# A change to a kernel

A Trainium2 kernel in Tile. Each change is traced through the code before it is run; then its result is given, and at the end why.

## The inputs

From the reference program:

~~~python
D_MODEL = 1024
BATCH = 1
SEQ = 256
DEPTH = 1
SSM_GROUP = 16
SSM_STATE = 64
SSM_WIDTH = D_MODEL // 2
SSM_GROUPS = SSM_WIDTH // SSM_GROUP
HEAD_DIM = 64
N_HEADS = D_MODEL // HEAD_DIM
N_KV = N_HEADS // 4
HPG = N_HEADS // N_KV
ATTN_WIDTH = N_HEADS * HEAD_DIM
KV_WIDTH = N_KV * HEAD_DIM
CMP_BLOCK = 32
CMP_STRIDE = 16
CMP_HIDDEN = 4 * HEAD_DIM
SLC_BLOCK = 64
SLC_TOPK = 16
WINDOW = 512
Q_CHUNK = 64
FORCED_SCORE = 1e4
IN_WIDTH = ATTN_WIDTH + 6 * KV_WIDTH + 3 * N_HEADS + SSM_WIDTH + 2 * D_MODEL
N_GROUPS = 4
EXP_PER_GROUP = 8
N_EXPERTS = N_GROUPS * EXP_PER_GROUP
TOPK_IN_GROUP = 2
D_EXPERT = D_MODEL // 4
MOE_BLOCK = 128
EPS = 1e-6
NEG = -1e30
kernel_name = "hybrid_s5_nsa_hmoe_adaln"
~~~

The reference program's inputs, by name, type and shape:

~~~text
x: float32 [1, 256, 1024]
c: float32 [1, 1024]
ada_w: float32 [1, 1024, 6144]
ada_b: float32 [1, 6144]
norm1_g: float32 [1, 1024]
w_in: float32 [1, 1024, 5168]
ssm_lam_re: float32 [1, 32, 64]
ssm_lam_im: float32 [1, 32, 64]
ssm_log_dt: float32 [1, 32]
ssm_b_re: float32 [1, 32, 64, 16]
ssm_b_im: float32 [1, 32, 64, 16]
ssm_c_re: float32 [1, 32, 16, 64]
ssm_c_im: float32 [1, 32, 16, 64]
ssm_d: float32 [1, 32, 16]
ssm_w_glu: float32 [1, 512, 512]
ssm_w_o: float32 [1, 512, 1024]
nsa_cmp_pos: float32 [1, 2, 32, 64]
nsa_cmp_w1: float32 [1, 2, 2048, 256]
nsa_cmp_w2: float32 [1, 2, 256, 64]
nsa_w_o: float32 [1, 1024, 1024]
w_out: float32 [1, 1024, 1024]
norm2_g: float32 [1, 1024]
moe_w_group: float32 [1, 1024, 4]
moe_b_group: float32 [1, 4]
moe_w_expert: float32 [1, 1024, 32]
moe_b_expert: float32 [1, 32]
moe_w_gate: float32 [1, 32, 1024, 256]
moe_w_up: float32 [1, 32, 1024, 256]
moe_w_down: float32 [1, 32, 256, 1024]
final_g: float32 [1024]
~~~

## The kernel

This version passes the check below. Parts that the changes do not touch are left out, as marked.

~~~python
import math
from contextlib import ExitStack, nullcontext
import concourse.bass as bass
import concourse.tile as tile
from concourse import mybir
from concourse.bass import ds
from concourse._compat import with_exitstack
F32 = mybir.dt.float32
F32R = mybir.dt.float32r
BF16 = mybir.dt.bfloat16
AF = mybir.ActivationFunctionType
ALU = mybir.AluOpType
AX = mybir.AxisListType
PSUM = bass.MemoryType.PSUM
L = 256
D = 1024
EPS = 1e-6
NEG = -1e30
PI = math.pi
MAGIC = 12582912.0
GELU_C = math.sqrt(2.0 / math.pi)
CAP = 64
NE = 32
NW = 4
BLOCKS = [(e, 2, 64) for e in range(0, NW, 2)] + [(e, 4, 32) for e in range(NW, NE, 4)]
NA, NE_, ND, NF, NG = 5, 1, 3, 5, 3
POOL_LO = (("vs", 0), ("vs", 1), ("q1", 0))
_PK = {}
# ... lines 29 to 36 left out
NPK = _n
# ... lines 38 to 40 left out
WIN = ["ks", "kw", "vs", "vw", "q0", "q1", "q2", "q3",
       "ga0", "gs0", "ga1", "gs1", "ga2", "gs2", "ga3", "gs3"]
@with_exitstack
def hybrid(ctx: ExitStack, tc: tile.TileContext, A, out, dbg=None, stop=None):
    nc = tc.nc
    V, S, G, T = nc.vector, nc.scalar, nc.gpsimd, nc.tensor
    if dbg is None:
        def dbg(name, ap):
            return None
    def f32(ap):
        return ap.bitcast(F32)
    cp = ctx.enter_context(tc.tile_pool(name="cp", bufs=1))
    ringA = ctx.enter_context(tc.tile_pool(name="ringA", bufs=NA))
    rings = [ringA]
    turn = [0]
    def set_rings(pools):
        rings[:] = pools
        turn[0] = 0
    def room(name, e, shape, pool=None):
        if pool is None:
            pool = rings[turn[0] % len(rings)]
            turn[0] += 1
        t = pool.tile([128, 2048], F32, name=f"{name}{e}", tag="w")
        n = 1
        for s_ in shape:
            n *= s_
        v = t[:, :n]
        return v.rearrange("p (a b) -> p a b", a=shape[0]) if len(shape) == 2 else v
    class Late:
        def __init__(self, tag_):
            self.tag_ = tag_
        def tile(self, shape, dt, name, tag):
            return proj.tile(shape, dt, name=name, tag=self.tag_)
    def load(src, shape, name, pool=None):
        v = room(name, "", shape, pool)
        nc.sync.dma_start(v, src)
        return v
    prs = ctx.enter_context(ExitStack())
    proj = prs.enter_context(tc.tile_pool(name="proj", bufs=1))
    ssm_stack = ctx.enter_context(ExitStack())
    sp = ssm_stack.enter_context(tc.tile_pool(name="sp", bufs=1, side="right"))
    wps = ctx.enter_context(ExitStack())
    wp = wps.enter_context(tc.tile_pool(name="wp", bufs=1, side="right"))
    prep = ctx.enter_context(ExitStack())
    pp = prep.enter_context(tc.tile_pool(name="pp", bufs=1, side="right"))
    pas, pbs = ctx.enter_context(ExitStack()), ctx.enter_context(ExitStack())
    psa = pas.enter_context(tc.tile_pool(name="psa", bufs=1, space=PSUM, side="right"))
    psb = pbs.enter_context(tc.tile_pool(name="psb", bufs=1, space=PSUM))
    def bank(nm, tag):
        return (psa if tag in ("mm", "o") else psb).tile([128, 512], F32, name=nm, tag=tag, bufs={"mm": 2, "s": 3, "pt": 2, "o": 1}[tag])
    pk = cp.tile([128, NPK1], F32, name="pk")
    x = cp.tile([128, 2, D], F32, name="x")
    for b in range(2):
        nc.sync.dma_start(x[:, b], A["x"][b])
        if b == 0:
            nc.sync.dma_start(pk[:, 0:NPK0], A["pk"][:, 0:NPK0])
    pkb = pp.tile([128, 1024], F32, name="pkb")
    win = {}
    def load_win(nm):
        if nm not in win:
            win[nm] = load(A["win"][WIN.index(nm)], [8, 256], f"win_{nm}")
    ada1, slab = [], []
    for k in range(8):
        ada1.append(load(A["adat"][k], [8, 256], f"ada1_{k}"))
        if k == 1:
            nc.sync.dma_start(pkb, A["pk"][:, NPK1:NPK])
        if k == 6:
            nc.sync.dma_start(pk[:, NPK0:NPK1], A["pk"][:, NPK0:NPK1])
        if k % 2 == 0:
            two = room("slab", k, [2, 1024])
        nc.sync.dma_start(two[:, k % 2], A["w4"][k])
        slab.append(two[:, k % 2])
    rb = cp.tile([1, 36], F32, name="rb")
    nc.sync.dma_start(rb, A["rb"])
    def P(name):
        a, b = _PK[name]
        return pk[:, a:b] if b <= NPK1 else pkb[:, a - NPK1:b - NPK1]
    Vc = sp.tile([128, 16, 2, 160], F32, name="Vc")
    V.memset(Vc, 0.0)
    bw = pp.tile([128, 16, 2, 128], F32, name="bw")
    V.memset(bw, 0.0)
    ident = cp.tile([128, 128], F32, name="ident")
    G.memset(ident, 1.0)
    G.affine_select(out=ident, in_=ident, compare_op=ALU.is_equal, fill=0.0, base=0, pattern=[[-1, 128]], channel_multiplier=1)
    identb = cp.tile([128, 128], BF16, name="identb")
    V.tensor_copy(identb, ident)
    I32 = mybir.dt.int32
    itok = pp.tile([128, 128], I32, name="itok", tag="it")
    G.iota(itok, pattern=[[1, 4], [4, 32]], base=0, channel_multiplier=0)
    tk = pp.tile([128, 128], F32, name="tk")
    V.tensor_copy(tk, itok)
    iq = cp.tile([128, 1], I32, name="iq")
    G.iota(iq, pattern=[[0, 1]], base=0, channel_multiplier=4)
    tq = cp.tile([128, 1], F32, name="tq")
# ... lines 135 to 137 left out
    icmp = cp.tile([128, 16], I32, name="icmp")
    G.iota(icmp, pattern=[[16, 16]], base=31, channel_multiplier=0)
    cend = cp.tile([128, 16], F32, name="cend")
    V.tensor_copy(cend, icmp)
    mask0 = cp.tile([128, 272], BF16, name="mask0")
# ... lines 143 to 146 left out
    maskc1 = cp.tile([128, 16], BF16, name="maskc1")
    V.tensor_scalar(cend, cend, -128.0, None, op0=ALU.add)
    V.tensor_scalar(maskc1, cend, tq, NEG, op0=ALU.is_gt, op1=ALU.mult)
    V.memset(maskc1[:, 15:16], NEG)
    rowv = cp.tile([128, 1], F32, name="rowv")
    V.tensor_scalar(rowv, tq, 31.0, None, op0=ALU.is_ge)
    onesb = cp.tile([128, 128], BF16, name="onesb")
    V.memset(onesb, 1.0)
    ltri = cp.tile([128, 128], BF16, name="ltri")
    G.affine_select(out=ltri, in_=onesb, compare_op=ALU.is_gt, fill=0.0, base=0, pattern=[[1, 128]], channel_multiplier=-1)
    it1 = pp.tile([128, 256], I32, name="it1", tag="it")
    G.iota(it1, pattern=[[1, 256]], base=1, channel_multiplier=0)
    itok1 = cp.tile([128, 256], F32, name="itok1")
    V.tensor_copy(itok1, it1)
    desc = cp.tile([128, 8], F32, name="desc")
    V.tensor_scalar(desc, itok1[:, 0:8], -1.0, 9.0, op0=ALU.mult, op1=ALU.add)
    tok1 = cp.tile([128, 2, 2], F32, name="tok1")
    for b in range(2):
        V.tensor_scalar(tok1[:, b], tq.to_broadcast([128, 2]), 128.0 * b + 1.0, None, op0=ALU.add)
    def rsqrt1(o, last, part, pool, nm):
        v_ = pool.tile([128, 1], F32, name=nm + "v")
        h_ = pool.tile([128, 1], F32, name=nm + "h")
        t_ = pool.tile([128, 1], F32, name=nm + "t")
        V.tensor_scalar(v_, last, part, 1.0 / D, op0=ALU.add, op1=ALU.mult)
        V.tensor_scalar(h_, last, part, -0.5 / D, op0=ALU.add, op1=ALU.mult)
        V.tensor_scalar(o.bitcast(I32), v_.bitcast(I32), -0.5, 1597463007.0, op0=ALU.mult, op1=ALU.add)
        for _ in range(3):
            V.scalar_tensor_tensor(t_, o, h_, o, op0=ALU.mult, op1=ALU.mult)
            V.scalar_tensor_tensor(o, t_, 1.5, o, op0=ALU.add, op1=ALU.mult)
    mp = cp
    csb = mp.tile([128, 8, 32], F32, name="csb")
    ct = mp.tile([128, 8], F32, name="ct")
    S.activation(ct, P("c"), AF.Tanh, scale=0.5)
    V.tensor_scalar(ct, ct, 0.5, 0.5, op0=ALU.mult, op1=ALU.add)
    V.tensor_mul(ct, ct, P("c"))
    V.tensor_copy(csb, ct.unsqueeze(2).to_broadcast([128, 8, 32]))
    scr = sp.tile([128, 4480], F32, name="scr")
    xn = scr[:, 0:2048].rearrange("p (b d) -> p b d", b=2)
    xnT = scr[:, 2048:4096].rearrange("p (k t) -> p k t", k=8)
    ss = mp.tile([128, 2], F32, name="ss")
    rstd = mp.tile([128, 2], F32, name="rstd")
# ... lines 188 to 196 left out
    modT = mp.tile([128, 4, 8], F32, name="modT")
    Gm = mp.tile([128, 2, 8], F32, name="Gm")
    def mod_sum(slot, vec, k, tag):
        pm_k = bank(f"pm{vec}{k}", tag)
        for j in range(2):
            for t in range(4):
                T.matmul(pm_k[32 * t:32 * t + 32, 0:256], lhsT=csb[:, 2 * t + j], rhs=slot[:, 2 * t + j], start=j == 0, stop=j == 1, tile_position=(0, 32 * t))
        ms = (pp if vec == 0 else at).tile([128, 256], F32, name=f"msk{vec}{k}", tag=f"msk{vec}", bufs=2 - vec // 2)
        S.copy(ms, pm_k[:, 0:256])
        return pm_k, ms, vec, k
    def mod_end(pm_k, ms, vec, k):
        for v in range(2):
            T.transpose(pm_k[:, 256 + 128 * v:384 + 128 * v], ms[:, 128 * v:128 * v + 128], ident)
        mr = mp.tile([128, 2], F32, name=f"mr{vec}{k}", tag="mr", bufs=2)
        V.tensor_reduce(mr, pm_k[:, 256:512].rearrange("p (v t r) -> p v t r", v=2, t=4)[:, :, :, 0], axis=AX.X, op=ALU.add)
        V.tensor_add(modT[:, vec:vec + 2, k], mr, P("ada_b").rearrange("p (v k) -> p v k", k=8)[:, vec:vec + 2, k])
        V.scalar_tensor_tensor(Gm[:, vec // 2, k:k + 1], modT[:, vec + 1, k:k + 1], 1.0, P("n1g" if vec == 0 else "n2g")[:, k:k + 1], op0=ALU.add, op1=ALU.mult)
    hTh = proj.tile([128, 8, 256], F32R, name="hTh", tag="hTh")
    hTl = proj.tile([128, 8, 256], F32R, name="hTl", tag="hTl")
    whi = proj.tile([128, 2, 1024], F32R, name="whi", tag="whi")
    wlo = proj.tile([128, 2, 1024], F32R, name="wlo", tag="wlo")
    parts = [0]
    def halves():
        parts[0] += 1
        return whi[:, parts[0] % 2], wlo[:, parts[0] % 2]
    def flat(a_):
        return a_.rearrange("p m t -> p (m t)")
    def split(src, nm, npart=2):
# ... lines 225 to 237 left out
    def mm3(o, ah, al, bh, bl, start, stop):
        T.matmul(o, lhsT=ah, rhs=bh, start=start, stop=False)
        T.matmul(o, lhsT=ah, rhs=bl, start=False, stop=False)
        pe_last[0] = T.matmul(o, lhsT=al, rhs=bh, start=False, stop=stop)
    ADA = {"vc": 8, "ks": 9, "kw": 10, "vs": 11, "vw": 12, "ng": 13, "gs1": 14, "gs3": 15,
           "q0": 16, "gs0": 17, "q1": 18, "ga0": 19, "q2": 20, "ga1": 21, "q3": 22, "ga2": 23}
    SUM = {"ga0": 16, "q2": 17, "ga1": 18, "gs2": 19, "ga2": 20, "ga3": 21, "nwo1": 22, "nwo3": 23}
    def tick(nm):
        while mod_due:
            with tc.issue_after(pe_last[0].ins):
                mod_end(*mod_due.pop(0))
        if nm in ADA:
            with tc.issue_after((pool_last if ADA[nm] > 15 else pe_last)[0].ins):
                ada_next(ADA[nm])
        if nm in SUM:
            ada_sum(SUM[nm])
    def mmtile(nm):
        return psa.tile([128, 512], F32, name=nm, tag="mm", bufs=2)
    def proj_T(nm):
        load_win(nm)
        w = split(win[nm], nm)
        o = mmtile(f"pj_{nm}").rearrange("p (m t) -> p m t", m=2)
        for k in range(8):
            for m in range(2):
                c = slice(128 * m, 128 * m + 128)
                mm3(o[:, m], w[k][0][:, c], w[k][1][:, c], hTh[:, k], hTl[:, k], k + m == 0, k + m == 8)
        tick(nm if nm != "q0" else "")
        return o
    def proj_N(nm):
        load_win(nm)
        w = split(win[nm], nm)
        o = mmtile(f"pj_{nm}").rearrange("p (m t) -> p m t", m=2)
        for k in range(8):
            for b in range(2):
                sl = slice(128 * b, 128 * b + 128)
                h_, l_ = hTh[:, k, sl], hTl[:, k, sl]
                mm3(o[:, b], h_, l_, w[k][0], w[k][1], k + b == 0, k + b == 8)
        tick(nm)
        return o
    onesc = cp.tile([128, 128], F32, name="onesc")
    V.memset(onesc, 1.0)
    agr = {}
    def ada_next(sl):
# ... lines 281 to 287 left out
        a_ = agr[sl] = late.tile([128, 256], F32, name=f"agr{sl}", tag="agr", bufs=2)
# ... lines 289 to 299 left out
    def ada_sum(sl):
        with tc.issue_after(pe_last[0].ins):
            g = sl - 16
            pr_ = bank(f"prs{g}", "s")
            g_ = gb[g // 4][:, 256 * (g % 4):256 * (g % 4) + 256]
            T.matmul(pr_[:, 0:256], lhsT=onesc, rhs=agr[sl], start=True, stop=True)
            V.tensor_add(g_, g_, pr_[:, 0:256])
    U = scr[:, 3456:4480].rearrange("p (b g c) -> p b g c", b=2, g=16)
    o4 = [mmtile(f"pj_u{i}").rearrange("p (b n) -> p b n", b=2) for i in range(2)]
    o4 += [bank(f"pj_{nm}", tag).rearrange("p (m t) -> p m t", m=2) for nm, tag in (("kc", "o"), ("vc", "s"))]
    for k in range(8):
        mod_end(*mod_sum(ada1[k], 0, k, "s"))
        hf = pp.tile([128, 256], F32, name=f"hf{k}", tag="hf", bufs=2)
# ... lines 313 to 333 left out
    Wt = wp.tile([128, 16, 2, 128], F32, name="Wt")
    Tt = sp.tile([128, 16, 128], F32, name="Tt")
    Vt = Vc[:, :, :, 32:160]
    pows = sp.tile([128, 5, 2, 16], F32, name="pows")
    pwA = sp.tile([128, 8, 2, 16], F32, name="pwA")
    pwB = sp.tile([128, 8, 2, 16], F32, name="pwB")
    aS = sp.tile([128, 3, 2, 2, 16], F32, name="aS")
    def tiny(name):
        return pp.tile([128, 16], F32, name=name)
    dt_ = tiny("dt_")
    lrdt, mag, th, n_, r_, q_, sn, sh_, cs_ = (tiny(n) for n in ("lrdt", "mag", "th", "n_", "r_", "q_", "sn", "sh_", "cs_"))
    ebits = pp.tile([128, 16], mybir.dt.int32, name="ebits")
    def exp_(o, a_):
        V.tensor_scalar(r_, a_, -88.2, 88.2, op0=ALU.max, op1=ALU.min)
        V.tensor_scalar(n_, r_, 1.0 / math.log(2.0), MAGIC, op0=ALU.mult, op1=ALU.add)
        V.tensor_scalar(n_, n_, -MAGIC, None, op0=ALU.add)
        V.scalar_tensor_tensor(r_, n_, -0.693359375, r_, op0=ALU.mult, op1=ALU.add)
        V.scalar_tensor_tensor(r_, n_, 2.12194440e-4, r_, op0=ALU.mult, op1=ALU.add)
        S.activation(q_, r_, AF.Tanh, scale=0.5)
        V.tensor_scalar(ebits, n_, 127.0, 8388608.0, op0=ALU.add, op1=ALU.mult)
        V.tensor_scalar(r_, q_, -1.0, 1.0, op0=ALU.mult, op1=ALU.add)
        V.reciprocal(r_, r_)
        V.scalar_tensor_tensor(r_, q_, 1.0, r_, op0=ALU.add, op1=ALU.mult)
        V.tensor_mul(o, r_, ebits.bitcast(F32))
# ... lines 358 to 368 left out
    V.tensor_scalar(q_, r_, 0.25, None, op0=ALU.mult)
# ... lines 370 to 375 left out
        V.scalar_tensor_tensor(sn, sn, a_, sh_, op0=ALU.add, op1=ALU.mult)
        V.scalar_tensor_tensor(cs_, cs_, b_, sh_, op0=ALU.add, op1=ALU.mult)
    V.scalar_tensor_tensor(sn, sn, 1.0, q_, op0=ALU.add, op1=ALU.mult)
    V.scalar_tensor_tensor(cs_, cs_, -0.5, sh_, op0=ALU.add, op1=ALU.mult)
    V.tensor_scalar(cs_, cs_, 1.0, None, op0=ALU.add)
    for _ in range(2):
        V.tensor_mul(q_, sn, sn)
        V.scalar_tensor_tensor(sn, sn, 2.0, cs_, op0=ALU.mult, op1=ALU.mult)
# ... lines 384 to 388 left out
    def cmul2(ore, oim, ar, ai, br, bi, t1, t2, t3, t4):
        for e, o_, p_, q_, a_, b_ in ((G, ore, br, bi, t1, t2), (V, oim, bi, br, t3, t4)):
            e.tensor_mul(a_, ar, p_)
            e.tensor_mul(b_, ai, q_)
            (e.tensor_sub if e is G else e.tensor_add)(o_, a_, b_)
    def cmul(eng, ore, oim, ar, ai, br, bi, t1, t2):
        eng.tensor_mul(t1, ar, br)
        eng.tensor_mul(t2, ai, bi)
        eng.tensor_sub(ore, t1, t2)
        eng.tensor_mul(t1, ar, bi)
        eng.tensor_mul(t2, ai, br)
        eng.tensor_add(oim, t1, t2)
# ... lines 401 to 417 left out
    def bc(a):
        return a.unsqueeze(2).to_broadcast([128, 16, 16])
    def h3(a):
        return a.rearrange("p (g h) -> p g h", g=16)
    B0 = pp.tile([128, 16, 2, 32], F32, name="B0")
    G.memset(B0, 0.0)
    bcur = [[pp.tile([128, 16, 16], F32, name=f"b{r}{i}") for r in range(2)] for i in range(2)]
    gw = pp.tile([128, 2, 16, 16], F32, name="gw")
# ... lines 426 to 450 left out
    pk4 = pp.tile([128, 9, 2, 16], F32, name="pk4")
# ... lines 452 to 461 left out
    for i_ in range(3):
        if i_:
            sq, sq_ = pp.tile([128, 2, 16], F32, name=f"sq{i_}"), sq
# ... lines 465 to 469 left out
    sct = sp.tile([128, 2, 16, 8], F32, name="sct")
    sct2 = sp.tile([128, 2, 16, 8], F32, name="sct2")
    R = sp.tile([128, 3, 16, 9], F32, name="R")
# ... lines 473 to 495 left out
    skip = pp.tile([32, 16, 32], F32, name="skip")
# ... lines 497 to 509 left out
    adar = ctx.enter_context(tc.tile_pool(name="adar", bufs=1))
    adt = adar.tile([128, 2048], F32, name="adt", tag="w").rearrange("p (h t n) -> p h t n", h=2, t=4)
    ringE = ctx.enter_context(tc.tile_pool(name="ringE", bufs=NE_))
# ... lines 513 to 521 left out
    def sc8(a):
        return a.unsqueeze(3).to_broadcast([128, 2, 16, 8])
    sctv = [sp.tile([128, 2, 16, 8], F32, name=f"sctv{i}") for i in range(2)]
# ... lines 525 to 557 left out
    at = ap_.enter_context(tc.tile_pool(name="at", bufs=1))
    cmps = ctx.enter_context(ExitStack())
    cz = cmps.enter_context(tc.tile_pool(name="cz", bufs=1, side="right"))
    KV2 = cz.tile([128, 2, 4, 128], F32, name="KV2")
    for i, nm in enumerate(("kc", "vc")):
# ... lines 563 to 576 left out
    with tc.issue_after(kv_last.ins):
        for q in range(4):
            for jp in range(4):
                S.copy(Tt4[32 * jp:32 * jp + 32, q, :, 32 * jp:128], pst[32 * q:32 * q + 32, :, 0:128 - 32 * jp])
    def gelu2(o, ps_, tmp, tmp2, scale=None):
        S.activation(tmp, ps_, AF.Square)
        V.tensor_scalar(tmp, tmp, 0.044715, 1.0, op0=ALU.mult, op1=ALU.add)
        V.tensor_mul(tmp, tmp, ps_)
        S.activation(tmp2, tmp, AF.Tanh, scale=GELU_C)
        V.scalar_tensor_tensor(o, tmp2, 1.0, ps_, op0=ALU.add, op1=ALU.mult)
    KS = at.tile([128, 4, 528], F32R, name="KS")
    KL = at.tile([128, 4, 528], F32R, name="KL")
    for gp in range(2):
        G.memset(f32(KL[64 - 64 * gp:128 - 64 * gp].rearrange("p (m two) t -> p m two t", two=2)[:, :, gp]), 0.0)
    def keys(nm, offs):
        o = proj_T(nm)
        for gp in range(2):
            own = slice(64 * gp, 64 * gp + 64)
            for b in range(2):
                src = o[own, :, 128 * b:128 * b + 128]
                for hv in range(2):
                    hs = slice(64 * hv, 64 * hv + 64)
                    dst = KS[hs].rearrange("p (m two) t -> p m two t", two=2)[:, :, gp, offs[b]:offs[b] + 128]
                    (S.copy if hv == gp else V.tensor_copy)(dst, src)
                V.tensor_sub(KL[own].rearrange("p (m two) t -> p m two t", two=2)[:, :, gp, offs[b]:offs[b] + 128], src,
                             f32(KS[own].rearrange("p (m two) t -> p m two t", two=2)[:, :, gp, offs[b]:offs[b] + 128]))
    keys("ks", (128, 0))
    pc = psb.tile([128, 512], F32, name="pc", tag="pt", bufs=2)
    for n in range(4):
# ... lines 606 to 609 left out
        blk = cz.tile([128, 2, 4, 4, 16], F32, name=f"blk{n}", tag="blk", bufs=2)
# ... lines 611 to 619 left out
    ch = cz.tile([128, 256], F32, name="ch")
    ca = cz.tile([128, 256], F32, name="ca")
    cb = cz.tile([128, 256], F32, name="cb")
    gelu2(ch, pc[:, 0:256], ca, cb)
    pch = psb.tile([128, 512], F32, name="pch", tag="pt", bufs=2)
    for m in range(2):
        T.transpose(pch[:, 128 * m:128 * m + 128], ch[:, 128 * m:128 * m + 128], ident)
    hid = cz.tile([128, 2, 128], F32, name="hid")
    S.activation(hid, pch[:, 0:256], AF.Copy, scale=0.5)
    pkc = psb.tile([128, 512], F32, name="pkc", tag="pt", bufs=2)
# ... lines 630 to 639 left out
    vcn = at.tile([64, 64], F32, name="vcn")
    S.copy(vcn, pkc[0:64, 64:128])
    vcz = at.tile([64, 2, 4, 64], F32, name="vcz")
    bm = at.tile([64, 4], F32, name="bm")
    V.tensor_reduce(bm, ident[0:64, 0:64].rearrange("p (h n) -> p h n", n=16), axis=AX.X, op=ALU.add)
    rep = at.tile([64, 2, 2, 2, 16], F32, name="rep")
# ... lines 646 to 648 left out
    pvr = psb.tile([128, 512], F32, name="pvr", tag="pt", bufs=2)
# ... lines 650 to 658 left out
    vv = at.tile([128, 2, 2, 256], F32, name="vv")
    for i, nm in enumerate(("vs", "vw")):
# ... lines 661 to 668 left out
    ogs = at.tile([48, 256], F32, name="ogs")
# ... lines 670 to 672 left out
    gt = at.tile([128, 2, 48], F32, name="gt")
    V.tensor_copy(gt, og[:, 256:384].rearrange("p (b c) -> p b c", b=2)[:, :, 0:48])
    V.tensor_scalar(gt, gt, 0.5, 0.5, op0=ALU.mult, op1=ALU.add)
    dbg("gt", gt)
    dbg("KS", f32(KS))
    stp = ap_.enter_context(tc.tile_pool(name="stp", bufs=1))
    sys_ = ctx.enter_context(ExitStack())
    sy = sys_.enter_context(tc.tile_pool(name="sy", bufs=1, side="right"))
    yTh = stp.tile([128, 4, 256], F32R, name="yTh")
    yTl = stp.tile([128, 4, 256], F32R, name="yTl")
    y_last = [None]
    def outputs(o, hb, tl):
        for jj in range(4):
            for m in range(3):
                for q in range(4):
                    gp = 8 * hb + 4 * tl + q
                    dst = o[32 * q:32 * q + 32, tl].rearrange("p (b j c) -> p j b c", b=2, j=4)[:, jj]
                    if m == 0:
                        lw, rw = Tt[:, gp, 32 * jj:32 * jj + 32], U[:, :, gp]
                    else:
                        lw, rw = Vt[:, gp, m - 1, 32 * jj:32 * jj + 32], Ls[:, 0:8, m - 1, gp].rearrange("p k s -> p s k")
                    y_last[0] = T.matmul(dst, lhsT=lw, rhs=rw, start=m == 0, stop=m == 2, tile_position=(0, 32 * q))
    for hb in range(2):
# ... lines 696 to 698 left out
        of = o.rearrange("p m t -> p (m t)")
        ya = sy.tile([128, 512], F32, name=f"ya{hb}", tag="ya")
        yb = sy.tile([128, 512], F32, name=f"yb{hb}", tag="yb")
# ... lines 702 to 709 left out
    gbp = ctx.enter_context(tc.tile_pool(name="gbp", bufs=1, side="right"))
    gb = [gbp.tile([128, 1024], F32, name=f"gb{i}") for i in range(2)]
# ... lines 712 to 714 left out
    late = lats.enter_context(tc.tile_pool(name="late", bufs=1, side="right"))
    oTh = late.tile([128, 8, 256], F32R, name="oTh")
    oTl = late.tile([128, 8, 256], F32R, name="oTl")
    ats = ctx.enter_context(ExitStack())
    aw = ats.enter_context(tc.tile_pool(name="aw", bufs=1, side="right"))
    def glu():
# ... lines 721 to 729 left out
        for mh in range(2):
            h_, l_ = flat(yTh[:, 2 * mh:2 * mh + 2]), flat(yTl[:, 2 * mh:2 * mh + 2])
            za = aw.tile([128, 768], F32, name=f"za{mh}", tag="pr", bufs=2)[:, 0:512]
            zb = aw.tile([128, 768], F32, name=f"zb{mh}", tag="pr", bufs=2)[:, 0:512]
# ... lines 734 to 739 left out
    def gate(nm):
        o = proj_T(nm)
        tg[nm] = late.tile([128, 512], F32, name=f"t_{nm}")
        S.activation(tg[nm], flat(o), AF.Tanh, scale=0.5)
    def ssm_out(n):
        gate(f"gs{n}")
        t = tg[f"gs{n}"]
        w = split(load(A["wso"][n], [4, 256], f"wso{n}"), f"wso{n}", 1)
        o = mmtile(f"p2_{n}").rearrange("p (m t) -> p m t", m=2)
        for k in range(4):
            for m in range(2):
                c = slice(128 * m, 128 * m + 128)
                mm3(o[:, m], w[k][0][:, c], w[k][1][:, c], yTh[:, k], yTl[:, k], k + m == 0, k + m == 4)
        V.scalar_tensor_tensor(t, t, 1.0, flat(o), op0=ALU.add, op1=ALU.mult)
    FILL = ((lambda: ssm_out(0),), (lambda: gate("ga0"), lambda: ssm_out(1)), (lambda: gate("ga1"), lambda: ssm_out(2)),
            (lambda: gate("ga2"), lambda: gate("ga3"), lambda: ssm_out(3)))
    for qc in range(4):
        G2_, ip = qc // 2, qc % 2
        o = proj_T(f"q{qc}") if qc else q0
        QS = aw.tile([128, 2, 2, 256], F32R, name=f"QS{qc}", tag="QS", bufs=2)
# ... lines 760 to 766 left out
        SC = aw.tile([128, 2, 4, 16], F32, name=f"SC{qc}", tag="SC", bufs=2)
        po = psa.tile([128, 2, 256], F32, name=f"po{qc}", tag="o", bufs=1)
        pTs = [None, None]
        for ii in range(2):
            for gp in range(2):
# ... lines 772 to 775 left out
                s0 = psb.tile([128, 512], F32, name=f"s0{nm}", tag="s", bufs=3)
                s1 = psb.tile([128, 512], F32, name=f"s1{nm}", tag="s", bufs=3)
                s2 = psb.tile([128, 512], F32, name=f"s2{nm}", tag="s", bufs=3)
                def score(s_, t0, c0, n, masks):
                    T.matmul(s_[:, 0:n], lhsT=QS[:, ii, gp, t0:t0 + 128], rhs=KS[:, g, c0:c0 + n], start=True, stop=False)
                    T.matmul(s_[:, 0:n], lhsT=QS[:, ii, gp, t0:t0 + 128], rhs=KL[:, g, c0:c0 + n], start=False, stop=False)
                    for z, (a_, b_, m_) in enumerate(masks):
                        T.matmul(s_[:, a_:b_], lhsT=identb, rhs=m_, start=False, stop=z == len(masks) - 1)
# ... lines 784 to 786 left out
                st = aw.tile([128, 4, 4], F32, name=f"st{nm}", tag="st", bufs=4)
# ... lines 788 to 793 left out
                pr = aw.tile([128, 768], F32, name=f"pr{nm}", tag="pr", bufs=2)
# ... lines 795 to 802 left out
                pta = psb.tile([128, 512], F32, name=f"pta{nm}", tag="pt", bufs=2)
                ptb = psb.tile([128, 512], F32, name=f"ptb{nm}", tag="pt", bufs=2)
# ... lines 805 to 808 left out
                pT = aw.tile([128, 768], F32, name=f"pT{nm}", tag="pT", bufs=2)
# ... lines 810 to 818 left out
        cst = aw.tile([128, 2, 4], F32, name=f"cst{qc}", tag="cst", bufs=2)
        cst2 = aw.tile([128, 2, 4], F32, name=f"cst2{qc}", tag="cst2", bufs=2)
        V.tensor_reduce(cst, SC, axis=AX.X, op=ALU.max)
        V.tensor_tensor(SC, SC, cst.unsqueeze(3).to_broadcast([128, 2, 4, 16]), op=ALU.subtract)
        S.activation(SC, SC, AF.Exp, scale=0.125)
        V.tensor_reduce(cst, SC, axis=AX.X, op=ALU.add)
# ... lines 825 to 829 left out
        V.tensor_tensor(SC, SC, cst2.unsqueeze(3).to_broadcast([128, 2, 4, 16]), op=ALU.mult)
        ptc = psb.tile([128, 512], F32, name=f"ptc{qc}", tag="pt", bufs=2)
        for b in range(2):
            T.transpose(ptc[0:64, 128 * b:128 * b + 128], SC[:, b].rearrange("p h n -> p (h n)"), ident)
        pTc = aw.tile([64, 256], F32, name=f"pTc{qc}", tag="pTc", bufs=2)
# ... lines 835 to 849 left out
    ringD = ctx.enter_context(tc.tile_pool(name="ringD", bufs=ND))
# ... lines 851 to 853 left out
    mg = mgs.enter_context(tc.tile_pool(name="mg", bufs=1))
    perm = mg.tile([128, 128], F32, name="perm")
    V.tensor_scalar(perm, itok1[:, 0:128], tq, 1.0, op0=ALU.subtract, op1=ALU.is_equal)
    G2, sh2 = Gm[:, 1], modT[:, 2]
    g1b, g2b = gb
    wr = P("wr").rearrange("p (k e) -> p k e", k=8)
    wrs = mp.tile([128, 8, 36], F32, name="wrs")
    V.tensor_tensor(wrs, wr, G2.unsqueeze(2).to_broadcast([128, 8, 36]), op=ALU.mult)
    mgh = mg.tile([128, 8, 256], F32R, name="mgh")
    mgl = mg.tile([128, 8, 256], F32R, name="mgl")
    for m4 in range(4):
        ta, ts_ = tg[f"ga{m4}"], tg[f"gs{m4}"]
        w1s = split(nwo[m4], f"nwo{m4}")
        o1 = psb.tile([128, 2, 256], F32, name=f"p1_{m4}", tag="s", bufs=3)
# ... lines 868 to 872 left out
        V.scalar_tensor_tensor(ta, ta, 1.0, flat(o1), op0=ALU.add, op1=ALU.mult)
        V.tensor_add(ta, ta, ts_)
        S.activation(flat(mgh[:, 2 * m4:2 * m4 + 2]), ta, AF.Copy, scale=0.5)
        V.scalar_tensor_tensor(flat(mgl[:, 2 * m4:2 * m4 + 2]), ta, 0.5, flat(f32(mgh[:, 2 * m4:2 * m4 + 2])), op0=ALU.mult, op1=ALU.subtract)
    dbg("mgh", f32(mgh))
    prb = psa.tile([128, 512], F32, name="prb", tag="mm", bufs=2)
    for k in range(8):
        T.matmul(prb[0:1, 0:36], lhsT=sh2[:, k:k + 1], rhs=wr[:, k], start=k == 0, stop=k == 7)
    V.tensor_add(rb, rb, prb[0:1, 0:36])
    T.matmul(prb[:, 0:36], lhsT=onesc[0:1], rhs=rb, start=True, stop=True)
    rbias = mp.tile([128, 36], F32, name="rbias")
    S.copy(rbias, prb[:, 0:36])
    lats.close()
    ringF = ctx.enter_context(tc.tile_pool(name="ringF", bufs=NF, side="right"))
    pbs.close()
    pm_ = ctx.enter_context(tc.tile_pool(name="pm_", bufs=1, space=PSUM))
    ss2 = mp.tile([128, 2, 4], F32, name="ss2")
    plg = psa.tile([128, 2, 36], F32, name="plg", tag="o", bufs=1)
    px_due, pl_due = [], []
    def x2_T(n, b, xT):
        px = pm_.tile([128, 2, 128], F32, name=f"px{n}{b}", tag=f"acc{n % 2}{b}")
        for m in range(2):
            T.transpose(px[:, m], x[:, b, 256 * n + 128 * m:256 * n + 128 * m + 128], ident)
        S.copy(xT[:, :, 128 * b:128 * b + 128], px)
        pl_due.append((n, b, xT))
    def x2_logits(n, b, xT):
        for m in range(2):
            pe_last[0] = T.matmul(plg[:, b], lhsT=xT[:, m, 128 * b:128 * b + 128], rhs=wrs[:, 2 * n + m], start=n + m + b == 0, stop=n + m + b == 5)
    for n in range(4):
        wo = split(wout[n], f"wout{n}")
        cs = slice(256 * n, 256 * n + 256)
        tmp = mg.tile([128, 2, 256], F32, name=f"x2t{n}", tag="x2t", bufs=1)
        xT = mg.tile([128, 2, 256], F32, name=f"xT{n}", tag="xT", bufs=2)
        for b in range(2):
            sl = slice(128 * b, 128 * b + 128)
            o = mmtile(f"x2_{n}{b}")[:, 0:256]
            for k in range(8):
                mm3(o, mgh[:, k, sl], mgl[:, k, sl], wo[k][0], wo[k][1], k == 0, k == 7)
            with tc.issue_after(pe_last[0].ins):
                if pl_due:
                    x2_logits(*pl_due.pop(0))
                if px_due:
                    x2_T(*px_due.pop(0))
            V.tensor_tensor(tmp[:, b], o, g1b[:, cs], op=ALU.mult)
            V.tensor_add(x[:, b, cs], x[:, b, cs], tmp[:, b])
            S.activation(tmp[:, b], x[:, b, cs], AF.Square, accum_out=ss2[:, b, n:n + 1])
            px_due.append((n, b, xT))
    x2_T(*px_due.pop(0))
    while pl_due:
        x2_logits(*pl_due.pop(0))
    acc = [[pm_.tile([128, 512], F32, name=f"acc{b}{h}", tag=f"acc{b}{h}") for h in range(2)] for b in range(2)]
    with tc.issue_after(pe_last[0].ins):
        for h in range(2):
            for b in range(2):
# ... lines 927 to 931 left out
    rp = rq.enter_context(tc.tile_pool(name="rp", bufs=1, side="right"))
    mo = cp
    low8 = wr.rearrange("p k e -> p (k e)")[:, 0:64].rearrange("p (i j) -> p i j", i=8)
    V.tensor_tensor(low8, desc.unsqueeze(1).to_broadcast([128, 8, 8]), desc.unsqueeze(2).to_broadcast([128, 8, 8]), op=ALU.is_gt)
    rstd2 = rp.tile([128, 2], F32, name="rstd2")
    part = rp.tile([128, 2], F32, name="part")
# ... lines 938 to 941 left out
    lg = rp.tile([128, 2, 36], F32, name="lg")
# ... lines 943 to 945 left out
    pmr = ctx.enter_context(tc.tile_pool(name="pmr", bufs=1, space=PSUM, side="right"))
    for h in range(2):
        for b in range(2):
            f_ = slice(512 * h, 512 * h + 512)
            S.activation(x[:, b, f_], x[:, b, f_], AF.Copy, scale=rstd2[:, b:b + 1])
    def rt_(name, shape):
        return rp.tile([128, 2] + shape, F32, name=name)
    def bc3(a_, n):
        return a_.unsqueeze(2).to_broadcast([128, 2, n])
    def rank(vals, n, nm):
        cmp_ = csb.rearrange("p a b -> p (a b)")[:, 0:4 * n * n].rearrange("p (b i z j) -> p b i z j", b=2, i=n, z=2)
        r_ = rt_("rank" + nm, [n])
        one, oth = vals.unsqueeze(3).to_broadcast([128, 2, n, n]), vals.unsqueeze(2).to_broadcast([128, 2, n, n])
        V.tensor_tensor(cmp_[:, :, :, 1], one, oth, op=ALU.is_equal)
        V.tensor_tensor(cmp_[:, :, :, 0], one, oth, op=ALU.is_lt)
        V.tensor_tensor(cmp_[:, :, :, 1], cmp_[:, :, :, 1], low8[:, 0:n, 0:n].unsqueeze(1).to_broadcast([128, 2, n, n]), op=ALU.mult)
        V.tensor_reduce(r_, cmp_.rearrange("p b i z j -> p b i (z j)"), axis=AX.X, op=ALU.add)
        return r_
    gl = lg[:, :, 0:4]
    grank, goh, em, el = rank(gl, 4, "g"), rt_("goh", [4]), rt_("em", [4, 8]), rt_("el", [8])
    V.tensor_scalar(goh, grank, 0.5, None, op0=ALU.is_lt)
    gob = goh.unsqueeze(3).to_broadcast([128, 2, 4, 8])
    V.tensor_tensor(em, lg[:, :, 4:36].rearrange("p b (g e) -> p b g e", g=4), gob, op=ALU.mult)
    V.tensor_reduce(el, em.rearrange("p b g e -> p b e g"), axis=AX.X, op=ALU.add)
    erank, sel, msel = rank(el, 8, "e"), rt_("sel", [8]), rt_("msel", [32])
    V.tensor_scalar(sel, erank, 1.5, None, op0=ALU.is_lt)
    rw = mo.tile([128, 2, 2, 32], F32, name="rw")
    rk1, wsel = rw[:, 0], rw[:, 1]
    mselb = rp.tile([128, 2, 32], BF16, name="mselb")
    for m_ in (mselb, msel):
        V.tensor_tensor(m_.rearrange("p b (g e) -> p b g e", g=4), sel.unsqueeze(2).to_broadcast([128, 2, 4, 8]), gob, op=ALU.mult)
    prk = pmr.tile([128, 512], F32, name="prk", tag="dn1")[:, 0:96].rearrange("p (a e) -> p a e", a=3)
    T.matmul(prk[:, 0], lhsT=ltri, rhs=mselb[:, 0], start=True, stop=False)
# ... lines 979 to 981 left out
    T.matmul(prk[:, 2], lhsT=onesb, rhs=mselb[:, 1], start=False, stop=True)
    V.scalar_tensor_tensor(rk1[:, :, 0:NW], prk[:, 0:2, 0:NW], 1.0, msel[:, :, 0:NW], op0=ALU.add, op1=ALU.mult)
    V.scalar_tensor_tensor(rk1[:, :, NW:NE], prk[:, 0:2, NW:NE], CAP - 31.0, msel[:, :, NW:NE], op0=ALU.add, op1=ALU.mult)
    room_ = proj.tile([128, 2048], F32, name="room_", tag="wlo")
    xe = room_[:, 0:1024].rearrange("p (k s) -> p k s", k=8)
    O2 = room_[:, 1024:1536].rearrange("p (h b s) -> p h b s", h=2, b=2)
    OT2 = room_[:, 1536:2048].rearrange("p (h d) -> p h d", h=2)
    ty2 = g1b.rearrange("p (h d) -> p h d", h=2)
    count, due, dve_last, dve_half, act_last = [0], [], [None], [None], [None]
    def masks(i):
        e0, n, s_ = BLOCKS[i]
        O4 = O2[:, i % 2].rearrange("p b (e s) -> p b e s", e=n)
        for b in range(2):
            V.tensor_tensor(O4[:, b], rk1[:, b, e0:e0 + n].unsqueeze(2).to_broadcast([128, n, s_]), itok1[:, CAP - s_:CAP].unsqueeze(1).to_broadcast([128, n, s_]), op=ALU.is_equal)
        return O2[:, i % 2]
    own = mo.tile([128, 3, 4], F32, name="own")
# ... lines 998 to 1001 left out
    O_ = masks(0)
    mgs.close()
    mx = ctx.enter_context(ExitStack())
    mw = mx.enter_context(tc.tile_pool(name="mw", bufs=2))
    t2 = pk[:, 0:512].rearrange("p (h d) -> p h d", h=2)
    ringG = mx.enter_context(tc.tile_pool(name="ringG", bufs=NG))
    rest = rings[turn[0] % 6:] + rings[:turn[0] % 6]
    set_rings([adar, Late("hTh"), Late("hTl")] + rest[:4] + [ringD] + [ringF] * NF + [ringD] * 2 + rest[4:] + [Late("whi")] + [ringG] * NG)
    def gather(O, S_, nm):
        pg = pmr.tile([128, 4, 128], F32, name=f"pg{nm}", tag="pg")
        for k in range(8):
            for b in range(2):
                T.matmul(pg[:, k % 4, 0:S_], lhsT=x[:, b, 128 * k:128 * k + 128], rhs=O[:, b, 0:S_], start=b == 0, stop=b == 1)
            if k % 2:
                S.activation(xe[:, k, 0:S_], pg[:, k % 4, 0:S_], AF.Identity, bias=sh2[:, k:k + 1], scale=G2[:, k:k + 1])
            else:
                dve_last[0] = V.tensor_scalar(xe[:, k, 0:S_], pg[:, k % 4, 0:S_], G2[:, k:k + 1], sh2[:, k:k + 1], op0=ALU.mult, op1=ALU.add)
            if k == 3:
                dve_half[0] = dve_last[0]
    def slots(M, O, mt, mine, nm):
        pm = pmr.tile([128, 512], F32, name=f"pmeta{nm}", tag="pg")[0:M, 0:5]
        for b in range(2):
            T.matmul(pm, lhsT=O[:, b, 0:M], rhs=mt[:, b], start=b == 0, stop=b == 1)
        ws = mw.tile([128, 2], F32, name=f"ws{nm}", tag="ws", bufs=4)
        wt = mw.tile([128, 4], F32, name=f"wt{nm}", tag="wt")
        V.tensor_mul(wt[0:M], pm[:, 0:4], mine[0:M])
        V.tensor_reduce(ws[0:M, 0:1], wt[0:M], axis=AX.X, op=ALU.add)
        V.tensor_copy(ws[0:M, 1:2], pm[:, 4:5])
        return ws
    def ffn_block(n_e, s_, ws, wgu, wdn, nm, last, then=None):
        M = s_ * n_e
        gu = pmr.tile([128, 512], F32, name=f"gu{nm}", tag="gu")
        for k in range(8):
            for e in range(n_e):
                r = slice(s_ * e, s_ * e + s_)
                gl_ = T.matmul(gu[r], lhsT=xe[:, k, r], rhs=wgu(e, k), start=k == 0, stop=k == 7, tile_position=(0, s_ * e))
        if due:
            with tc.issue_after(gl_.ins):
                due.pop()()
        OT = OT2[:, count[0] % 2]
        V.tensor_scalar(OT[0:M], itok1[0:M], ws[0:M, 1:2], None, op0=ALU.is_equal)
        t = t2[:, count[0] % 2]
        count[0] += 1
        S.activation(t[0:M], gu[0:M, 0:256], AF.Tanh, scale=0.5)
        V.scalar_tensor_tensor(t[0:M], t[0:M], 1.0, gu[0:M, 0:256], op0=ALU.add, op1=ALU.mult)
        V.tensor_tensor(t[0:M], t[0:M], gu[0:M, 256:512], op=ALU.mult)
        if then:
            then()
        pa_ = pmr.tile([128, 512], F32, name=f"pa{nm}", tag="dn1")[:, 0:256].rearrange("p (c t) -> p c t", c=2)
        for c in range(2):
            T.transpose(pa_[:, c, 0:M], t[0:M, 128 * c:128 * c + 128], ident[0:M, 0:M])
        ac = mw.tile([128, 2, 128], F32, name=f"ac{nm}", tag="ac")
        S.activation(ac[:, :, 0:M], pa_[:, :, 0:M], AF.Copy, scale=0.5)
        for h in range(2):
            dn = (pmr if h else pm_).tile([128, 512], F32, name=f"dn{nm}{h}", tag=f"dn{h}")
            for c in range(2):
                for e in range(n_e):
                    r = slice(s_ * e, s_ * e + s_)
                    T.matmul(dn[r], lhsT=ac[:, c, r], rhs=wdn(e, c)[:, 512 * h:512 * h + 512], start=c == 0, stop=c == 1, tile_position=(0, s_ * e))
            ty = ty2[:, h]
            for c in (slice(0, 512),):
                act_last[0] = V.scalar_tensor_tensor(ty[0:M, c], dn[0:M, c], ws[0:M, 0:1], g2b[0:M, 512 * h + c.start:512 * h + c.stop], op0=ALU.mult, op1=ALU.mult)
        def sums():
            for h in range(2):
                for b in range(2):
                    sl = slice(128 * b, 128 * b + 128)
                    T.matmul(acc[b][h], lhsT=OT[0:M, sl], rhs=ty2[0:M, h], start=False, stop=last)
        if last:
            sums()
        else:
            due.append(sums)
    def weights():
        gm, gtmp, gsum, m1, m2 = rt_("gm", []), rt_("gtmp", [4]), rt_("gsum", []), rt_("m1", []), rt_("m2", [])
        o1, o2, etmp = rt_("o1", [8]), rt_("o2", [8]), rt_("etmp", [8])
        V.tensor_reduce(gm, gl, axis=AX.X, op=ALU.max)
        V.tensor_tensor(gtmp, gl, bc3(gm, 4), op=ALU.subtract)
        S.activation(gtmp, gtmp, AF.Exp)
        V.tensor_scalar(o1, erank, 0.5, None, op0=ALU.is_lt)
        V.tensor_sub(o2, sel, o1)
        V.tensor_reduce(m1, el, axis=AX.X, op=ALU.max)
        V.tensor_tensor(etmp, o2, el, op=ALU.mult)
        V.tensor_reduce(m2, etmp, axis=AX.X, op=ALU.add)
        V.tensor_sub(m2, m2, m1)
        S.activation(m2, m2, AF.Exp)
        V.tensor_reduce(gsum, gtmp, axis=AX.X, op=ALU.add)
        V.reciprocal(gsum, gsum)
        V.tensor_scalar(m1, m2, 1.0, None, op0=ALU.add)
# ... lines 1089 to 1091 left out
        V.tensor_tensor(o1, o1, bc3(m1, 8), op=ALU.mult)
        V.tensor_tensor(o2, o2, bc3(m2, 8), op=ALU.mult)
        V.tensor_add(o1, o1, o2)
        V.tensor_tensor(wsel.rearrange("p b (g e) -> p b g e", g=4), o1.unsqueeze(2).to_broadcast([128, 2, 4, 8]), gob, op=ALU.mult)
        meta = mo.tile([128, 2, 8, 5], F32, name="meta")
        V.tensor_copy(meta[:, :, :, 0:4], wsel.rearrange("p b (q e) -> p b q e", e=4))
        V.tensor_copy(meta[:, :, :, 4], tok1[:, :, 0:1].to_broadcast([128, 2, 8]))
        dbg("rk1", rk1)
        dbg("wsel", wsel)
        cnt = mo.tile([128, 32], I32, name="cnt")
        last_ = rp.tile([128, 32], F32, name="last_")
        V.tensor_copy(last_[:, 0:NW], prk[:, 2, 0:NW])
        V.tensor_scalar(last_[:, NW:NE], prk[:, 2, NW:NE], CAP - 32.0, None, op0=ALU.add)
        V.tensor_copy(cnt, last_)
        cmx = mo.tile([128, 1], I32, name="cmx")
        V.tensor_reduce(cmx, last_, axis=AX.X, op=ALU.max)
        return meta, cnt, cmx
    def prepared(i):
        e0, n_e, _ = BLOCKS[i]
        gather(O_, 128, f"q{i}")
        if i == 0:
            with tc.issue_after(dve_half[0].ins):
                rest_.append(weights())
            rq.close()
        return slots(128, O_, rest_[0][0][:, :, e0 // 4], own[:, 2 if n_e == 4 else e0 % 4 // 2], f"q{i}")
    rest_, wss = [], []
    for i, (e0, n_e, s_) in enumerate(BLOCKS):
        last = e0 + n_e == NE
        egu = [[None, None] for _ in range(n_e)]
        order_ = [(e, h) for e in range(n_e) for h in range(2)] if n_e == 2 else [(e, h) for h in range(2) for e in range(n_e)]
        for e, h in order_:
            egu[e][h] = load(A["egu"][e0 + e][:, 4 * h:4 * h + 4], [4, 512], f"gu{e0 + e}{h}")
        if not last:
            edn = [load(A["edn"][e0 + e], [2, 1024], f"ed{e0 + e}") for e in range(n_e)]
        else:
            edn = [room("edl", e, [2, 1024]) for e in range(n_e)]
            for h in range(2):
                for e in range(n_e):
                    last_ld = nc.sync.dma_start(edn[e][:, :, 512 * h:512 * h + 512], A["edn"][e0 + e][:, :, 512 * h:512 * h + 512])
        if i == 0:
            wss.append(prepared(0))
        if not last:
            with tc.issue_after(dve_last[0].ins):
                O_ = masks(i + 1)
        ffn_block(n_e, s_, wss[i], lambda e, k: egu[e][k // 4][:, k % 4], lambda e, c: edn[e][:, c], f"q{e0}", last,
                  None if last else lambda: wss.append(prepared(i + 1)))
    _, cnt, cmx = rest_[0]
    with tc.issue_after(last_ld.ins):
        fg = load(A["fg"].to_broadcast([128, 1024]), [1024], "fg")
    ss3 = mo.tile([128, 2, 2], F32, name="ss3")
    rstd3 = mo.tile([128, 2], F32, name="rstd3")
    part3 = mo.tile([128, 2], F32, name="part3")
    def squares():
        for h in range(2):
            for b in range(2):
                S.activation(room_[:, 512 * b:512 * b + 512], acc[b][h], AF.Square, accum_out=ss3[:, b, h:h + 1])
            if h == 0:
                V.tensor_scalar(part3, ss3[:, :, 0], D * EPS, None, op0=ALU.add)
    with tc.issue_after(act_last[0].ins):
        squares()
    cmax = nc.values_load(cmx[0:1, 0:1], min_val=0, max_val=256 + CAP - 32)
    with tc.If(cmax > CAP):
        with tc.For_i(0, NE) as e:
            ce = nc.values_load(cnt[0:1, ds(e, 1)], min_val=0, max_val=256 + CAP - 32)
            for blk_ in range(1, 256 // CAP + 1):
                with tc.If(ce > CAP * blk_):
                    nm = f"g{blk_}"
                    gu_ = [load(A["egu"][ds(e, 1), :, 4 * h:4 * h + 4].rearrange("o p k n -> p (o k) n"), [4, 512], f"gu{nm}{h}") for h in range(2)]
                    dn_ = load(A["edn"][ds(e, 1)].rearrange("o p k n -> p (o k) n"), [2, 1024], f"ed{nm}")
                    rc = mw.tile([128, 2, 2, 1], F32, name=f"rc{nm}", tag="rc")
                    V.tensor_copy(rc, rw[:, :, :, ds(e, 1)])
                    V.tensor_scalar(rc[:, 0], rc[:, 0], -float(CAP * blk_), None, op0=ALU.add)
                    gm_ = mw.tile([128, 2, 5], F32, name=f"gm{nm}", tag="gm")
# ... lines 1165 to 1167 left out
                    O = O2[:, 0]
                    V.tensor_tensor(O[:, :, 0:64], rc[:, 0].to_broadcast([128, 2, 64]), itok1[:, 0:64].unsqueeze(1).to_broadcast([128, 2, 64]), op=ALU.is_equal)
                    gather(O, 64, nm)
                    for b in range(2):
# ... lines 1172 to 1179 left out
    for b, c0, n in ((0, 0, 512), (0, 512, 512), (1, 0, 512), (1, 512, 512)):
        c, a_ = slice(c0, c0 + n), acc[b][c0 // 512][:, c0 % 512:c0 % 512 + n]
        if (b, c0) == (1, 0):
            S.activation(x[:, b, c], a_, AF.Copy, scale=rstd3[:, b:b + 1])
            G.tensor_mul(x[:, b, c], x[:, b, c], fg[:, c])
        else:
            V.scalar_tensor_tensor(x[:, b, c], a_, rstd3[:, b:b + 1], fg[:, c], op0=ALU.mult, op1=ALU.mult)
        nc.sync.dma_start(ov[b][:, c], x[:, b, c])
    return
def _lay(i):
    import numpy as np
    def kp(a):
        return a.reshape(-1, 128).T
# ... lines 1193 to 1203 left out
    pk["dskip"] = np.tile(i["ssm_d"][0].reshape(16, 32).T, (4, 1))
# ... lines 1205 to 1214 left out
    for n, nm in enumerate(("kc", "vc", "ks", "vs", "kw", "vw")):
# ... lines 1216 to 1228 left out
    o["wout"] = i["w_out"][0].reshape(8, 128, 4, 256).transpose(2, 1, 0, 3)
    gu = np.concatenate([i["moe_w_gate"][0].reshape(32, 8, 128, 256), i["moe_w_up"][0].reshape(32, 8, 128, 256)], axis=-1)
    o["egu"] = gu.transpose(0, 2, 1, 3)
    o["edn"] = i["moe_w_down"][0].reshape(32, 2, 128, 1024).transpose(0, 2, 1, 3)
    o["rb"] = np.concatenate([i["moe_b_group"][0], i["moe_b_expert"][0]])[None]
    aw = i["ada_w"][0].reshape(8, 128, 6, 8, 128)
# ... lines 1235 to 1238 left out
    o["ada_b"] = i["ada_b"]
    o["fg"] = i["final_g"][None]
    return {n: np.ascontiguousarray(a) for n, a in o.items()}
def kernel(**inputs):
# ... lines 1243 to 1248 left out
    arrays, A = {}, {}
    for name, a in _lay({n: _np.asarray(v) for n, v in inputs.items()}).items():
        arrays[f"in_{name}_dram"] = a
        A[name] = nc.dram_tensor(f"in_{name}_dram", a.shape, _mybir.dt.from_np(a.dtype), kind="ExternalInput").ap()
    out = nc.dram_tensor("out_0_dram", (1, L, D), F32, kind="ExternalOutput").ap()
    with _tile.TileContext(nc, schedule_with_timeline_sim=True) as tc:
        hybrid(tc, A, out)
    r = _run(nc, [arrays], core_ids=[0])
    return r.results[0]["out_0_dram"]
~~~

## The check

Each version is built for the chip and then run in the instruction-level simulator with its race detector on. The run must end, and the outputs must be finite and agree with the reference within bounds. A version can fail by a data race, a semaphore race, a deadlock, NaN or inf, wrong values, a read of memory that it has not written, or a refusal by the build. The simulator fills memory that was never written with NaN and refuses most reads of bytes that still belong to an earlier tile. Tile gives a tile its slot at its first write; tiles of one tag take their slots in the order in which the code first writes them, while other ready work may be reordered; a deadlock over slots is found when the kernel is built.

## Change 1, to the kernel above

~~~diff
--- before.py
+++ after.py
@@ -22,7 +22,8 @@
 CAP = 64
 NE = 32
 NW = 4
-BLOCKS = [(e, 2, 64) for e in range(0, NW, 2)] + [(e, 4, 32) for e in range(NW, NE, 4)]
+QUADS = [(e, 4, 32) for e in range(NW, NE, 4)]
+BLOCKS = QUADS[:2] + [(0, 2, 64)] + QUADS[2:3] + [(2, 2, 64)] + QUADS[3:]
 NA, NE_, ND, NF, NG = 5, 1, 3, 5, 3
 POOL_LO = (("vs", 0), ("vs", 1), ("q1", 0))
 _PK = {}
@@ -1008,14 +1009,15 @@
     rest = rings[turn[0] % 6:] + rings[:turn[0] % 6]
     set_rings([adar, Late("hTh"), Late("hTl")] + rest[:4] + [ringD] + [ringF] * NF + [ringD] * 2 + rest[4:] + [Late("whi")] + [ringG] * NG)
     def gather(O, S_, nm):
-        pg = pmr.tile([128, 4, 128], F32, name=f"pg{nm}", tag="pg")
         for k in range(8):
+            if k % 2 == 0:
+                pg = pmr.tile([128, 512], F32, name=f"pg{nm}{k}", tag=("pg", "gu")[k // 2 % 2])[:, 0:256].rearrange("p (k s) -> p k s", k=2)
             for b in range(2):
-                T.matmul(pg[:, k % 4, 0:S_], lhsT=x[:, b, 128 * k:128 * k + 128], rhs=O[:, b, 0:S_], start=b == 0, stop=b == 1)
+                T.matmul(pg[:, k % 2, 0:S_], lhsT=x[:, b, 128 * k:128 * k + 128], rhs=O[:, b, 0:S_], start=b == 0, stop=b == 1)
             if k % 2:
-                S.activation(xe[:, k, 0:S_], pg[:, k % 4, 0:S_], AF.Identity, bias=sh2[:, k:k + 1], scale=G2[:, k:k + 1])
+                S.activation(xe[:, k, 0:S_], pg[:, k % 2, 0:S_], AF.Identity, bias=sh2[:, k:k + 1], scale=G2[:, k:k + 1])
             else:
-                dve_last[0] = V.tensor_scalar(xe[:, k, 0:S_], pg[:, k % 4, 0:S_], G2[:, k:k + 1], sh2[:, k:k + 1], op0=ALU.mult, op1=ALU.add)
+                dve_last[0] = V.tensor_scalar(xe[:, k, 0:S_], pg[:, k % 2, 0:S_], G2[:, k:k + 1], sh2[:, k:k + 1], op0=ALU.mult, op1=ALU.add)
             if k == 3:
                 dve_half[0] = dve_last[0]
     def slots(M, O, mt, mine, nm):
@@ -1032,6 +1034,8 @@
         M = s_ * n_e
         gu = pmr.tile([128, 512], F32, name=f"gu{nm}", tag="gu")
         for k in range(8):
+            if last and due and k == 4:
+                due.pop()()
             for e in range(n_e):
                 r = slice(s_ * e, s_ * e + s_)
                 gl_ = T.matmul(gu[r], lhsT=xe[:, k, r], rhs=wgu(e, k), start=k == 0, stop=k == 7, tile_position=(0, s_ * e))
@@ -1116,18 +1120,26 @@
         return slots(128, O_, rest_[0][0][:, :, e0 // 4], own[:, 2 if n_e == 4 else e0 % 4 // 2], f"q{i}")
     rest_, wss = [], []
     for i, (e0, n_e, s_) in enumerate(BLOCKS):
-        last = e0 + n_e == NE
+        last = i == len(BLOCKS) - 1
+        if last:
+            fg = load(A["fg"].to_broadcast([128, 1024]), [1024], "fg")
         egu = [[None, None] for _ in range(n_e)]
         order_ = [(e, h) for e in range(n_e) for h in range(2)] if n_e == 2 else [(e, h) for h in range(2) for e in range(n_e)]
-        for e, h in order_:
+        for e, h in order_[:n_e] if last else order_:
             egu[e][h] = load(A["egu"][e0 + e][:, 4 * h:4 * h + 4], [4, 512], f"gu{e0 + e}{h}")
+        if last:
+            for e in range(n_e):
+                egu[e][1] = room("gul", e, [4, 512])
+            for q in range(0, 4, 2):
+                for e in range(n_e):
+                    nc.sync.dma_start(egu[e][1][:, q:q + 2], A["egu"][e0 + e][:, 4 + q:6 + q])
         if not last:
             edn = [load(A["edn"][e0 + e], [2, 1024], f"ed{e0 + e}") for e in range(n_e)]
         else:
             edn = [room("edl", e, [2, 1024]) for e in range(n_e)]
             for h in range(2):
                 for e in range(n_e):
-                    last_ld = nc.sync.dma_start(edn[e][:, :, 512 * h:512 * h + 512], A["edn"][e0 + e][:, :, 512 * h:512 * h + 512])
+                    nc.sync.dma_start(edn[e][:, :, 512 * h:512 * h + 512], A["edn"][e0 + e][:, :, 512 * h:512 * h + 512])
         if i == 0:
             wss.append(prepared(0))
         if not last:
@@ -1136,8 +1148,6 @@
         ffn_block(n_e, s_, wss[i], lambda e, k: egu[e][k // 4][:, k % 4], lambda e, c: edn[e][:, c], f"q{e0}", last,
                   None if last else lambda: wss.append(prepared(i + 1)))
     _, cnt, cmx = rest_[0]
-    with tc.issue_after(last_ld.ins):
-        fg = load(A["fg"].to_broadcast([128, 1024]), [1024], "fg")
     ss3 = mo.tile([128, 2, 2], F32, name="ss3")
     rstd3 = mo.tile([128, 2], F32, name="rstd3")
     part3 = mo.tile([128, 2], F32, name="part3")
~~~

### Trace

**Step 1. The diff by hunk.**
- `QUADS`/`BLOCKS`: block order becomes 4, 8, pair 0, 12, pair 2, 16, 20, 24, 28. It touches the indices of `masks`, `own`, `meta`, `wss` and the ring turns.
- `gather`: `pg` is now taken every two k, on tags "pg" and "gu" of `pmr` in turn, with a view of [128, 2, 128].
- `ffn_block`: in the last block the pending `sums` runs at k == 4, between the groups of `gu` matmuls.
- Main loop: `last` is by index. `fg` is loaded before the last block's weights. The second gate/up halves of the last block are `room("gul", ...)`, filled by two DMAs each. `last_ld` is gone.
- After the loop: the `issue_after(last_ld.ins)` load of `fg` is removed.

**Step 2. Block order.** `BLOCKS[0]` = (4, 4, 32). `rk1` for experts from 4 on is rank + 33, since `CAP - 31.0` is 33. `masks` compares with `itok1[:, 32:64]`, which is 33..64. For a pair with s_ = 64 it is `itok1[:, 0:64]` = 1..64, against rank + 1. The values agree in any order. M = 128 for both kinds. `own` takes index 2 for quads, 0 for e0 = 0, and 1 for e0 = 2. `meta` takes e0 // 4: block 0 takes 1, pair 2 takes 0. `wss[i]` is appended in i order. `QUADS[3:]` holds 16, 20, 24, 28, so the list has 9 entries covering 32 experts once, and the index form of `last` picks (28, 4, 32) as before.

**Step 3. PSUM in `gather`.** Does the "gu" tag collide with a live `gu`? For block i, `then()` runs after `V.tensor_tensor(t[0:M], t[0:M], gu[0:M, 256:512], ...)`, the last read of `gu`. So k = 0,1 take pg, k = 2,3 take gu after that read, k = 4,5 take pg after the readers of 0,1, and k = 6,7 take gu. `pmeta` then takes pg, and the next block's `gu` follows. Each tile is read by an ACT and a DVE instruction on one bank, and Tile serialises same-bank pairs of two engines. The Trainium skill says `first_mm` clears bits over the whole 2 KiB bank. Here the group for k closes before the group for k + 1 opens, so cleared bits of finished columns harm nothing. Tile sizes stay one bank per tag. `pg` is bound at k = 0 before use. This holds.

**Step 4. `sums` at k == 4 of the last block.** `due` holds the sums of block 24. They write `acc` banks with start=False, not the `gu` bank, so the half-done `gu` groups keep their bits. `OT` and `ty2` of block 24 were written in the previous call, and this block's `ty2` and `OT` writes come later. The later `if due:` then finds an empty list. The pop is not repeated.

**Step 5. The new DMAs.** `egu[e][1][:, q:q + 2]` with q = 0, 2 reads `A["egu"][e0 + e][:, 4:6]` and `[:, 6:8]`, shape [128, 2, 512] on each side. All four k rows of the half are written. `wgu(e, k)` reads `egu[e][1][:, k - 4]`, always a written row. No gap here.

**Step 6. First block is now twelve rooms.** The ring list holds adar 1, Late 2, `rest[:4]` 4, ringD 1, ringF 5, ringD 2, `rest[4:]` 2, Late whi 1, ringG 3. `rest` is rotated modulo 6, matching NA + NE_ = 6, so the length is 21, with turn reset to 0. Block 0 takes turns 0..11 and block 1 takes 12..23. Turns 21..23 need slots of block 0's weights. Block 0's compute depends only on its own loads, so those later DMAs wait and then proceed.

**Step 7. Where does `fg` land now, and how long does it live?** Loads before the last block: two pairs at 4 + 2 = 6 each give 12, and six quads at 8 + 4 = 12 each give 72, 84 in total. So `fg` has turn 84, and 84 % 21 = 0: ring 0, `adar`, opened with `bufs=1`, tag "w". Last block: four loads at 85..88, four "gul" at 89..92, four "edl" at 93..96.

`fg` is read only at the very end, by `G.tensor_mul(x[:, b, c], x[:, b, c], fg[:, c])` and the three `scalar_tensor_tensor`s, after the overflow code.

**Step 8. Who takes rooms between?** Inside `tc.If(cmax > CAP)` the Python loop `for blk_ in range(1, 256 // CAP + 1)` runs blk_ = 1..4, and each trip traces three loads:
- blk_ 1: turns 97, 98, 99
- blk_ 2: turns 100, 101, 102
- blk_ 3: `gu_` 103 and 104, `dn_` 105
- blk_ 4: 106, 107, 108

Turn 105 % 21 = 0, which is `adar` again. `dn_` of g3 needs adar's one slot while `fg` holds it. The slot is freed after fg's last reader, which lies behind the `If`; the `If` body is scheduled as one unit before those instructions. The load waits on the release, and the release waits on code after the block that contains the load.

**Step 9. Does the old placement have this?** Old turns: the loop used 96 loads (0..95), `fg` turn 96, overflow 97..108. The slot of 96 comes round at 117, beyond 108. The old position was safe by nine turns. Moving `fg` twelve turns ahead pulls the return to 105, inside the overflow range.

Could the hidden ring setup change this? Returning inside 97..108 needs a list length of 13 to 24. The printed entries other than `rest` already number 15, and the modulo 6 points to 21, which lies in that range. Hidden lines 1165–1167 and 1172–1179 could only add turns, not remove the twelve printed ones. That the overflow branch may not run with these inputs does not help, since slots are assigned when the kernel is built.

**Step 10. The dropped `issue_after(last_ld.ins)`.** It gave only queue order for the `fg` load; nothing else referred to `last_ld`. Its removal causes no race, since `fg`'s readers depend on its own DMA.

**Step 11. Weighing.** Index changes, PSUM alternation, the moved sums and the split DMAs all close. The one fault is the lifetime of `fg` in the 21-slot rotation: it sits in single-buffer `adar` across the overflow code, whose ninth load wants that same slot. It is certain at build on every schedule, so the forecast is a slot deadlock reported by the build.

Verdict before the run: it deadlocks (chance of passing: 6 in 100).

### Result

The version deadlocked.

~~~text
DeadlockException: Deadlock detected!
Tile edg3_5900 (needed by I-5690, BassTileConditionalBlock from kernel.py::1163) is waiting for a slot of tag 'w' of pool 'adar' (bufs=1); all of that tag's slots are held by fg_5564.
If the tiles on a line above must be live at the same time, raise bufs= for their tag or give some of them another tag.
  line 1264, in kernel: with _tile.TileContext(nc, schedule_with_timeline_sim=True) as tc:
~~~

## Trying a fix

Steps 7 and 8 found this fault: `fg_5564` holds the one slot of `adar` (turn 84), and `edg3_5900`, turn 105, waits for it inside the conditional at line 1163. A repair must give `fg` a slot outside that rotation, in a pool with spare ones.

~~~diff
--- before.py
+++ after.py
@@ -1123,5 +1123,5 @@
         last = i == len(BLOCKS) - 1
         if last:
-            fg = load(A["fg"].to_broadcast([128, 1024]), [1024], "fg")
+            fg = load(A["fg"].to_broadcast([128, 1024]), [1024], "fg", ringF)
         egu = [[None, None] for _ in range(n_e)]
         order_ = [(e, h) for e in range(n_e) for h in range(2)] if n_e == 2 else [(e, h) for h in range(2) for e in range(n_e)]
~~~

A named pool leaves `turn` alone: the last block takes 84..95, the overflow code 96..107. `ringF` has five slots; `fg` keeps one, four `edl` rooms take the rest at 92..95. Turn 96 wants `ringF` again, but those four are released by the last block's matmuls, before the `If`. Turn 105 finds `adar` free after the last block. The remaining risk is a fault in the shared `gu` banks or in left-out overflow lines; it looks small. Chance of passing: 88 in 100.

The patched version passed the check.

The run confirms that `fg`, held in one of `ringF`'s five slots, no longer blocks the overflow rooms; the patched version was not run on a chip. The patch cures the fault for the check and keeps the early `fg` load. It gives up one of `ringF`'s five slots to `fg` until the end. The sentence before the patch that a repair must give `fg` a slot outside the rotation is too strict: `ringF` is itself in the list given to `set_rings`. The patch takes `fg` out of the turn count, and it is enough that each room which comes to `ringF` before `fg`'s last reader finds another slot there. The turns counted for the patch, like those of steps 7 and 8, rest on left-out lines that set the length of `rings`. Sending the overflow room that comes to `adar` to a pool with a free slot would be another repair. The shared `gu` banks and the moved sums passed along, with no run testing either alone.

## Why change 1 failed

The deciding rule is the code's own rotation, `rings[turn[0] % len(rings)]`, together with a pool of one slot. That a conditional's body is scheduled as one unit comes from Tile, so a room inside it cannot wait for a reader that must itself wait for that conditional block, as `fg`'s readers must here. Before the change, `fg` was the last load before the overflow code, and the rotation did not return to its place within the rooms that followed.

On a chip. The build stops while the instructions are being ordered, so no program exists and nothing reaches a chip.

The trace in hindsight. The forecast was right, and steps 7 and 8 decided it. Step 9's margin also recounts: 96 + 21 = 117, nine past 108.

Steps 6, 7 and 8 rest on a `rings` list of six entries, which left-out lines set; the message fits that length. The doubts closed in steps 2 to 5 and 10 concern code that the patched version also contains, and it passed. The trace named no second fault.

To carry over. When a load with a late last reader is moved earlier in a rotating list of pools, recount its turn and every later turn up to its last reader, including rooms inside conditional blocks. No turn may need the slot that it still holds where that reader must wait for that turn's room or for the conditional block that contains it; a pool with spare slots may be asked again.
